# A change to a kernel

A Trainium2 kernel in raw Bass. Each change is traced through the code before it is run; then its result is given, and at the end why.

## The inputs

From the reference program:

~~~python
D_MODEL = 1024
BATCH = 1
SEQ = 512
DEPTH = 1
D_FF = 2816
D_PLE = 256
D_GMLP = D_MODEL
N_SGU_GROUPS = 4
CHUNK = 128
D_POOL = D_MODEL
POOL_WINDOWS = (2, 4, 8, 16)
N_POOL_GROUPS = len(POOL_WINDOWS)
D_IN = 2 * D_GMLP + D_POOL + 2 * D_MODEL
EPS = 1e-6
PLE_DIM = 256
D_MIX = D_MODEL
HEAD_DIM = 64
RMS_EPS = 1e-6
CONV_W = D_MIX // 4
CONV_K = 3
NSA_HEADS = 6
NSA_KV_HEADS = 2
NSA_GROUP = NSA_HEADS // NSA_KV_HEADS
NSA_W = NSA_HEADS * HEAD_DIM
NSA_KV_W = NSA_KV_HEADS * HEAD_DIM
CMP_BLOCK = 32
CMP_STRIDE = 16
SLC_BLOCK = 64
SLC_TOPK = 16
WIN = 512
Q_BLOCK = 128
FORCE_SCORE = 1e4
DIL_PAIRS = ((128, 1), (512, 4), (2048, 16))
DIL_HEADS_PER_PAIR = 2
DIL_HEADS = DIL_HEADS_PER_PAIR * len(DIL_PAIRS)
DIL_W = DIL_HEADS * HEAD_DIM
DIL_BLOCK = 128
IN_SIZES = ((CONV_W,) * 4
            + (NSA_W,) + (NSA_KV_W,) * 6
            + (NSA_HEADS * 3, NSA_W)
            + (DIL_W,) * 4)
D_IN_2 = sum(IN_SIZES)
_drawn_inputs = setup_inputs
def setup_inputs(seed=0):
    out = dict(first_inputs(seed))
    for name, value in second_inputs(seed + 1).items():
        if name != "x":
            out[name + "_2"] = value
    return out
def setup_inputs(seed=0):
    import zlib
    import numpy as np
    out = dict(_drawn_inputs(seed))
    spreads = {}
    factors = {'ffn1_pre_g': 4.346,
     'ffn1_post_g': 6.114,
     'mix_pre_g': 3.965,
     'sgu_norm_g': 23.774,
     'sgu_b': 8.0,
     'pool_scale': 6.094,
     'mix_post_g': 4.649,
     'ffn2_pre_g': 7.28,
     'ffn2_post_g': 8.0,
     'ple_pre_g': 8.0,
     'ple_post_g': 5.193,
     'norm_mix_2': 3.697,
     'conv_b_2': 34.098,
     'cmp_pe_2': 3.257,
     'p_2': 4.297,
     'w_ple_gate_2': 6.116,
     'w_ple_proj_2': 4.275}
    for name, (base, spread) in spreads.items():
        noise = np.random.default_rng([zlib.crc32(name.encode()), seed]).standard_normal(out[name].shape)
        drawn = base * np.exp(spread * noise) if base else spread * noise
        out[name] = __import__('jax').numpy.asarray(drawn.astype(out[name].dtype))
    for name, factor in factors.items():
        out[name] = (out[name] * factor).astype(out[name].dtype)
    return out
~~~

## The kernel

This version passes the check below. Parts that the changes do not touch are left out, as marked.

~~~python
from contextlib import ExitStack
import concourse.bass as bass
from concourse import mybir
F32 = mybir.dt.float32
F32R = mybir.dt.float32r
BF16 = mybir.dt.bfloat16
ALU = mybir.AluOpType
ACT = mybir.ActivationFunctionType
AX = mybir.AxisListType.X
T = 512
D = 1024
FF = 2816
KD = D // 128
NEG = -1.0e30
EPS = 1e-6
NRAW = 3
NSPLIT = 3
AHEAD = 2
# ... lines 19 to 21 left out
class Queue:
    def __init__(self, sem):
        self.sem, self.count, self.items, self.met = sem, 0, [], {}
    def put(self, make, *after, inc=True):
        waits = []
        for tok in flat(after):
            key = tok[0].name
            if self.met.get(key, 0) < tok[1]:
                self.met[key] = tok[1]
                waits.append(tok)
        self.items.append((waits, make, self.sem if inc else None))
# ... lines 33 to 36 left out
    def run(self, eng):
        for waits, make, sem in self.items:
# ... lines 39 to 41 left out
            if sem is not None:
# ... lines 43 to 51 left out
def now(*toks):
    last = {}
    for s, v in flat(toks):
        if s.name not in last or last[s.name][1] < v:
            last[s.name] = (s, v)
    return list(last.values())
class Ring:
    def __init__(self, aps):
        self.aps, self.free, self.at = aps, [[] for _ in aps], 0
    def take(self):
        i = self.at % len(self.aps)
        self.at += 1
        return i, self.aps[i], self.free[i]
class Operand:
    def __init__(self, hi, lo, first=0):
        self.hi, self.lo, self.first = hi, lo, first
# ... lines 68 to 73 stand in the diff
        def sem(name):
            return ctx.enter_context(nc.semaphore(name))
        base, top = 16512, 229344
        place = {"at": base}
        def at(name, shape, dt, offset):
            return nc.alloc_sbuf_tensor_at(name, shape, dt, offset=offset)
# ... lines 80 to 88 left out
        h, _ = sb("h", [128, KD, T], F32)
        xh, _ = sb("xh", [128, KD, T], F32R)
        xl, _ = sb("xl", [128, KD, T], F32R)
# ... lines 92 to 96 left out
        raw, _ = sb("raw", [128, NRAW, 1024], F32)
        whi, _ = sb("whi", [128, NSPLIT, 1024], F32R)
        wlo, _ = sb("wlo", [128, NSPLIT, 1024], F32R)
        act_t, _ = sb("act_t", [128, 4, T], F32)
        tmp_t, _ = sb("tmp_t", [128, 4, T], F32)
        sq_t, _ = sb("sq_t", [128, 2, T], F32)
        rpre, _ = sb("rpre", [128, T], F32)
        rtok, _ = sb("rtok", [128, 4], F32)
        m_o = place["at"]
        place["at"] += 12 * 1024
        vnt, _ = sb("vnt", [128, 4, 256], F32)
        ident, _ = sb("ident", [128, 128], F32)
        identb, _ = sb("identb", [128, 128], BF16)
        ones, _ = sb("ones", [128, 128], F32)
        cols, _ = sb("cols", [128, 104], F32)
        half, _ = sb("half", [128, 16], F32)
        mcaus, _ = sb("mcaus", [128, 128], BF16)
        mband, _ = sb("mband", [128, 2, 128], BF16)
        md4, _ = sb("md4", [128, 2, 128], BF16)
        md16, _ = sb("md16", [128, 2, 128], BF16)
        mcmp, _ = sb("mcmp", [128, 4, 31], F32)
        eps, _ = sb("eps", [128, 1], F32)
        inv, _ = sb("inv", [128, 16], F32)
        gates, _ = sb("gates", [128, 4, 18], F32)
        mv, _ = sb("mv", [128, 4, 2], F32)
        bnst, _ = sb("bnst", [128, 4, 2, 6], F32)
        lnr, _ = sb("lnr", [128, 4], F32)
# ... lines 124 to 127 left out
        emb = at("emb", [128, 4, T], F32, ah_o)
# ... lines 129 to 136 left out
        dq = at("dq", [128, 3, T], F32, bh_o + 14336)
# ... lines 138 to 157 left out
        G = [ctx.enter_context(nc.psum_tensor(f"G{i}", [128, T], F32)) for i in range(4)]
        X = [ctx.enter_context(nc.psum_tensor(f"X{i}", [128, T], F32)) for i in range(4)]
        gfree = [[] for _ in range(4)]
        xfree = [[] for _ in range(4)]
        pe, dve, sca, pool, sp = (Queue(sem(n)) for n in ("s_pe", "s_dve", "s_act", "s_pool", "s_sp"))
# ... lines 163 to 165 left out
        def load(q, dst, src, *after, waits=1):
            n_sem[0] += 1
            s = sem(f"s_ld{n_sem[0]}")
            q.put(lambda e: e.dma_start(dst, src).then_inc(s, 16), *after, inc=False)
            return (s, 16)
        def mm(o, lhs, rhs, start, stop, *after, inc=False):
            return pe.put(lambda e: e.matmul(o, lhs, rhs, start=start, stop=stop), *after, inc=inc)
        def tr(o, i, idn, *after, inc=False):
            return pe.put(lambda e: e.transpose(o, i, idn), *after, inc=inc)
        def act(o, i, fn, *after, **kw):
            return sca.put(lambda e: e.activation(o, i, fn, **kw), *after)
        def copy(q, o, i, *after):
            if q is sca:
                return act(o, i, ACT.Copy, *after)
            return q.put(lambda e: e.tensor_copy(o, i), *after)
        def tt(q, o, i0, i1, op, *after):
            return q.put(lambda e: e.tensor_tensor(o, i0, i1, op), *after)
        def stt(o, i0, s, i1, op0, op1, *after):
            return dve.put(lambda e: e.scalar_tensor_tensor(o, i0, s, i1, op0, op1), *after)
        def ts(q, o, i, s1, s2, op0, op1, *after):
            if s2 is None:
                return q.put(lambda e: e.tensor_scalar(o, i, s1, None, op0), *after)
            return q.put(lambda e: e.tensor_scalar(o, i, s1, s2, op0, op1), *after)
        def red(o, i, op, *after, **kw):
            return dve.put(lambda e: e.tensor_reduce(o, i, AX, op, **kw), *after)
        def rec(o, i, *after):
            return dve.put(lambda e: e.reciprocal(o, i), *after)
        acts = Ring([act_t[:, i, :] for i in range(4)])
        tmps = Ring([tmp_t[:, i, :] for i in range(4)])
        sqs = Ring([sq_t[:, i, :] for i in range(2)])
        units = []
        split_done, pe_done = [], []
# ... lines 198 to 200 left out
        def add_units(pieces_of, nk, wid):
            first = len(units)
# ... lines 203 to 205 left out
        def plain(w, parts, row0=0):
# ... lines 207 to 214 left out
        def send(j):
            pieces, nk, wid = units[j]
            s = j % NRAW
            after = split_done[j - NRAW] if j >= NRAW else []
            v = raw[:, s, 0:nk * wid].rearrange("p (k c) -> p k c", k=nk)
            for p0, p1, k0, n, o, c, src in pieces:
                dst = v[p0:p1, k0:k0 + n, o:o + c] if o is not None else c(v[p0:p1, k0])
                sp.put(lambda e, dst=dst, src=src: e.dma_start(dst, src).then_inc(raw_sem[s], 16), after, inc=False)
                raw_count[s] += 16
            raw_tok.append((raw_sem[s], raw_count[s]))
        def split(j):
            pieces, nk, wid = units[j]
            n = nk * wid
            r, d = j % NRAW, j % NSPLIT
            used = pe_done[j - NSPLIT] if j >= NSPLIT else None
            hi = act(whi[:, d, 0:n], raw[:, r, 0:n], ACT.Copy, raw_tok[j], used)
# ... lines 231 to 241 stand in the diff
                try:
                    next(background[0])
                    return
                except StopIteration:
                    background.pop(0)
# ... lines 247 to 284 stand in the diff
        at_bank = [0]
        def gemm_tile(n):
            b = at_bank[0] % 2
            at_bank[0] += 1
            ahead(n)
            d = n % NSPLIT
            for k in range(KD):
                for wi, xi in ((0, 0), (0, 1), (1, 0)):
                    w, x = (whi, wlo)[wi][:, d, k * 128:(k + 1) * 128], (XO.hi, XO.lo)[xi][:, k, :]
                    s, e = k == 0 and wi + xi == 0, k == KD - 1 and wi == 1
                    t = mm(G[b][:, :], w, x, s, e, split_done[n], XO.ready[k], gfree[b] if s else None, inc=e)
                if k % 2:
                    pump()
            pe_done.append(t)
# ... lines 299 to 301 left out
        def split_tile(i, t, tok, x, k):
            hi = act(x.hi[:, k, :], t, ACT.Copy, tok, x.war[k])
            lo = tt(dve, x.lo[:, k, :], t, x.hi[:, k, :].bitcast(F32), ALU.subtract, hi, x.war[k])
# ... lines 305 to 307 left out
        XO, AO, BO = Operand(xh, xl), Operand(ah, al), Operand(bh, bl)
        PO = Operand(bh, bl, 4)
        A = a
        plan = {}
        def ffn_units(name, wg, wu, wd):
            for hf, (g0, g1) in enumerate(((0, 6), (6, 11))):
# ... lines 314 to 320 left out
                for c in range(2):
                    plan[name, "dn", hf, c] = add_units(plain(wd, [(c * 512, c * 512 + 512)], g0 * 256),
                                                        2 * (g1 - g0), 512)
        def two(name, w, nk, c0=0):
            for c in range(2):
                plan[name, c] = add_units(plain(w, [(c0 + c * 512, c0 + c * 512 + 512)]), nk, 512)
        def inter(names):
            for c in range(2):
                for name, w, nk, c0 in names:
                    plan[name, c] = add_units(plain(w, [(c0 + c * 512, c0 + c * 512 + 512)]), nk, 512)
        ffn_units("ffn1", A["ffn1_w_gate"][0], A["ffn1_w_up"][0], A["ffn1_w_down"][0])
        win = A["w_in"][0]
        two("v", win, KD, D)
        two("u", win, KD, 0)
        two("c", win, KD, 2 * D)
        inter([("ga", win, KD, 3 * D), ("oa", A["w_out_a"][0], KD, 0)])
# ... lines 337 to 343 stand in the diff
        for name, parts in (("dq", [(2578, 2962)]), ("dk", [(2962, 3346)]), ("dv", [(3346, 3730)]),
                            ("vg", [(1792, 1920), (2048, 2194)])):
            plan[name] = add_units(plain(w2, parts), KD, sum(c1 - c0 for c0, c1 in parts))
        def column(*parts):
            o, got = 0, []
            for c0, c1 in parts:
                got.append((0, 128, 0, KD, o, c1 - c0, w2[:, c0:c1].rearrange("(k p) c -> p k c", p=128)))
                o += c1 - c0
            units.append((got, KD, 128))
            return len(units) - 1
# ... lines 354 to 394 left out
        def col(name, m):
            return cols[:, colat[name] + m:colat[name] + m + 1]
# ... lines 397 to 399 left out
        k_ones = pool.put(lambda e: e.memset(ones[:, :], 1.0))
        k_eps = pool.put(lambda e: e.memset(eps[:, :], EPS))
        k_g = tr(X[2][:, 0:8], grow, ident[0:8, 0:8], g_tok, k_id, inc=True)
        k_cols = copy(dve, cols[:, 0:8], X[2][:, 0:8], k_g)
        xfree[2] = [k_cols]
        tmps.free[3] = [k_g]
        def lo(k):
            XO.ready[k] = [stt(XO.lo[:, k, :], h[:, k, :], col("ffn1_pre_g", k), XO.hi[:, k, :].bitcast(F32), ALU.mult,
                               ALU.subtract, XO.ready[k])]
        h_tok = [None] * KD
        for k in range(KD):
            b = (0, 1)[k % 2]
            for i in range(4):
                t = tr(X[b][:, i * 128:(i + 1) * 128], xrow[:, i, k * 128:(k + 1) * 128], ident[:, :],
                       x_tok[k // 2], k_id, xfree[b], inc=(i == 3))
            h_tok[k] = copy(dve, h[:, k, :], X[b][:, :], t)
            xfree[b] = [h_tok[k]]
            XO.ready[k] = [act(XO.hi[:, k, :], h[:, k, :], ACT.Copy, h_tok[k], k_cols, scale=col("ffn1_pre_g", k))]
            if k:
                lo(k - 1)
            if k in (1, 3, 5):
                split(k // 2)
        lo(KD - 1)
        f_tok = [[t] for _ in range(KD)]
        hs = [h[:, m, :] for m in range(KD)]
        fs = [f[:, m, :] for m in range(KD)]
        def sqrt_soon():
# ... lines 427 to 433 stand in the diff
                    self.k_acc = act(self.acc, tile, ACT.Square, tok, fr)
                    return
                i, s, fr = sqs.take()
# ... lines 437 to 541 stand in the diff
                        gfree[p] = [k]
                        k1 = act(s, s, ACT.Silu, k)
                        i, t, fr = tmps.take()
                        k = tt(dve, t, G[2 + p][:, :], rpre[:, :], ALU.mult, done[2 + p], fr)
                        gfree[2 + p] = [k]
                        k = tt(pool, t, t, s, ALU.mult, k1, k)
                        acts.free[si] = [k]
                        split_tile(i, t, k, *hid(2 * (g - g0) + p))
# ... lines 550 to 578 stand in the diff
                for k in range(self.n):
                    (self.p if k < 8 else self.q).war[k % 8] = self.war[k]
        class Pair:
            def __init__(self, p, q):
                self.p, self.q = p, q
            def __getitem__(self, at):
                return self.p[at] if at[1] < 8 else self.q[:, at[1] - 8, :]
        k_idb = k_inv = k_mc = k_mb = k_md = k_cm = k_half = k_wst = sgb_t = pw_t = None
        def prepare():
            nonlocal k_idb, k_inv, k_mc, k_mb, k_md, k_cm, k_half, k_wst, sgb_t, pw_t, k_cols
            ti, rows, fr = tmps.take()
# ... lines 590 to 607 left out
            k_cols = copy(dve, cols[:, :], X[2][:, 0:104], k_g)
            xfree[2] = [k_cols]
            tmps.free[ti] = [k_g]
            k_half = [ts(dve, half[:, 8 * n:8 * n + 8], cols[:, colat[w]:colat[w] + 8], 0.5, None, ALU.mult, None,
# ... lines 612 to 630 left out
            for n, (d, md) in enumerate(((4, md4), (16, md16))):
# ... lines 632 to 637 left out
                kp = mm(X[3][:, n * 128:n * 128 + 128], oh, oh, True, True, ko, inc=True)
                mt = scr[:, 0, 128 + n * 128:256 + n * 128]
                kd = ts(dve, mt, X[3][:, n * 128:n * 128 + 128], -1.0, -NEG, ALU.add, ALU.mult, kp)
                k0 = copy(pool, md[:, 0, :], mt, kd)
                k_md.append(pool.put(lambda e, md=md, mt=mt: e.affine_select(
                    out=md[:, 1, :], in_=mt, pattern=[[-1, 128]], channel_multiplier=1, **keep), kd))
                xfree[3] = [kd]
            for k in range(4):
                BO.war[k] = now(t, k_md, k_cm, kp)
            yield
        background.append(prepare())
        st = ffn("ffn1", first_stats(), 0, "mix_pre_g", pumps=(3,))
# ... lines 650 to 656 stand in the diff
                gfree[i] = [v_tok[i][c]]
                k_bn = dve.put(lambda e, i=i, c=c, v=v: e.bn_stats(bnst[:, i, c, :], v), v_tok[i][c])
        rtok_free[0] = now(rtok_free, v_tok)
        for i in range(4):
            k_ag = dve.put(lambda e, i=i: e.bn_aggr(mv[:, i, :], bnst[:, i, :, :]), k_bn)
        k = act(lnr[:, :], mv[:, :, 1], ACT.Sqrt, k_ag, k_eps, bias=eps[:, 0:1])
        k_lr = rec(lnr[:, :], lnr[:, :], k)
        for i in range(4):
            k_ln[i] = ts(dve, vtok[:, i, :], vtok[:, i, :], mv[:, i, 0:1], lnr[:, i:i + 1], ALU.subtract, ALU.mult,
                         k_lr, v_tok[i])
        def sgu(j, si, u, k_u):
# ... lines 668 to 671 left out
            ti, s, fr = tmps.take()
# ... lines 673 to 682 left out
        for c in range(2):
            done = gemm(plan["u", c], XO, 4, pumps=(1, 3))
            drain_background()
            for m in range(4):
                j = 4 * c + m
                si, u, fr = acts.take()
# ... lines 689 to 691 left out
        def pooled(gi):
# ... lines 693 to 698 left out
            for n in range(2):
                di = 2 * gi + n
                ti, s, fr = tmps.take()
# ... lines 702 to 710 left out
        def windows(c):
            for m in range(4):
# ... lines 713 to 715 left out
                lo, src, k = 0, cpad[:, m, :], [k_c[m], k_csum[0]]
# ... lines 717 to 727 left out
            if c:
                k_cend.append(k4)
            yield
        for c in range(2):
            done = gemm(plan["c", c], XO, 4, pumps=(1, 3))
            drain_background()
            if c == 0:
                k_pad = pool.put(lambda e: e.memset(cpad[:, :, 0:16], 0.0), k_sgu)
                k_c = [k_pad] * 4
            for m in range(4):
                k_c[m] = tt(dve, cpad[:, m, 16:528], G[m][:, :], rpre[:, :], ALU.mult, st.k, done[m], k_c[m], k_sgu)
                gfree[m] = [k_c[m]]
# ... lines 740 to 775 stand in the diff
        def use_a(j, ps, s, toks):
            y_tok[j] = tt(dve, fs[j], ps, s, ALU.mult, toks, k_cend, k_sgu)
            return y_tok[j]
        def use_b(j, ps, s, toks):
            ti, t, fr = tmps.take()
            k0 = tt(dve, t, ps, s, ALU.mult, toks, fr)
            k = tt(pool, t, t, fs[j], ALU.add, k0, y_tok[j])
            f_tok[j] = [k]
            tmps.free[ti] = None
            later.append(lambda: split_tile(ti, t, k, AO, j))
# ... lines 786 to 802 stand in the diff
                    t = tr(X[3][:, i * 128:(i + 1) * 128], prow[:, i, k * 128:(k + 1) * 128], ident[:, :],
                           k_p, xfree[3], inc=(i == 3))
                ti, s, fr = tmps.take()
                kc = copy(dve, s, X[3][:, :], t, fr)
                xfree[3] = [kc]
                PO.war[4 + k] = now(*after)
                split_tile(ti, s, kc, PO, 4 + k)
                yield
# ... lines 811 to 837 stand in the diff
            for m, d in enumerate(dst):
                got.append(stt(d, G[m][:, :], scale[m] if scale else 1.0, rpre[:, :], ALU.mult, ALU.mult, st.k, done[m],
# ... lines 840 to 846 stand in the diff
        k_dv = []
        for i in range(4):
            k_dv.append(act(dv[:, i, :], G[i][:, 0:384], ACT.Copy, done[i], k_b2, st.rt, scale=rtok[:, i:i + 1]))
            gfree[i] = [k_dv[i]]
        ptrs = Ring([ptr[:, i, :] for i in range(3)])
        prbs = Ring([prb[:, i, :] for i in range(4)])
        for r_ in (ptrs, prbs):
            r_.free = [now(f_tok) for _ in r_.aps]
        n_stat = [0]
        k_stat = [pool.put(lambda e: e.memset(stat[:, :], 0.0), f_tok)]
# ... lines 857 to 861 left out
        class Bank:
            def __init__(self, ap, free, i):
                self.ap, self.of, self.i = ap, free, i
# ... lines 865 to 877 left out
        def qk(q, k, k0, i, masks, nm, den, *after):
# ... lines 879 to 882 left out
            for mi, (o, mw, m) in enumerate(masks):
                t = mm(bank.ap[:, o:o + mw], identb[:, :], m, False, mi == len(masks) - 1,
                       k_idb, k_mc, k_mb, k_md, inc=(mi == len(masks) - 1))
# ... lines 886 to 890 left out
        def turn_p(pi, p, nb, k, q):
            bank = turn("t", t_banks)
            for b in range(nb):
                t = tr(bank.ap[:, b * 128:(b + 1) * 128], p[:, b * 128:(b + 1) * 128], ident[:, :], k, bank.free,
                       inc=(b == nb - 1))
            prbs.free[pi] = [t]
            ti, o, fr = ptrs.take()
# ... lines 898 to 1112 left out
        done = gemm(plan["vg"], XO, 4, by_token=True, pumps=(1, 3))
# ... lines 1114 to 1118 left out
        rtok_free[0] = now(rtok_free, k_dv, k_v, k_gt)
# ... lines 1120 to 1127 left out
        for (name, m), n in tiles_in:
# ... lines 1129 to 1139 left out
            elif name == "h":
                u, cv = cac[:, m, :], ccv[:, m, :]
                w = lambda n, m=m: cols[:, colat["conv_w_2"] + 2 * n + m:colat["conv_w_2"] + 2 * n + m + 1]
                si, s, fr = acts.take()
# ... lines 1144 to 1150 left out
            else:
                si, s, fr = acts.take()
                kept[name, m] = (si, s, store_tile(n, s, fr))
                acts.free[si] = [kept[name, m][2]]
            for last_tile, other, first in ((("z", 1), "h", 0), (("dz", 2), None, 5)):
                if (name, m) == last_tile:
# ... lines 1157 to 1159 left out
                    for j, ((si, s, _), k) in enumerate(sil):
                        ti, t, fr = tmps.take()
# ... lines 1162 to 1165 left out
        drain_background()
# ... lines 1167 to 1169 left out
        for c in range(2):
            done = gemm(plan["out2", c], AO, 4, pumps=(3,) if c else (), ks=out2_k)
            for m in range(4):
                j = 4 * c + m
                h_tok[j] = tt(dve, hs[j], G[m][:, :], hs[j], ALU.add, done[m], h_tok[j])
                gfree[m] = [h_tok[j]]
                split_tile(None, hs[j], h_tok[j], XO, j)
        drain_background()
        k_att = now(f_tok, ptrs.free, prbs.free)
        class Final(Sums):
            def __init__(self):
                Sums.__init__(self)
                self.gained = []
            def tile(self, j):
                if j < 4:
                    self.gather(hs[j], h_tok[j])
                else:
                    self.add(hs[j], h_tok[j], j == KD - 1, sqs if j < 6 else acts)
# ... lines 1188 to 1194 stand in the diff
            k0 = tt(dve, t, ps, s, ALU.mult, tk, fr)
            h_tok[j] = tt(dve if j > 5 else pool, hs[j], hs[j], t, ALU.add, k0, h_tok[j], XO.ready[j])
            tmps.free[ti] = [h_tok[j]]
            last.tile(j)
            return k0
        gated("pg2", "pp2", PO, use_p2, None, hooks=({}, last.hooks()), soon=True)
        last.factor()
        orow = out[0].rearrange("(i p) c -> p i c", p=128)
        banks = [(X[1], xfree, 1), (X[2], xfree, 2), (X[3], xfree, 3)] + [(G[i], gfree, i) for i in range(4)]
        for n in range(8):
            hf, i = n // 4, n % 4
# ... lines 1206 to 1215 left out
            sp.put(lambda e, i=i, hf=hf, r=r: e.dma_start(orow[:, i, hf * 512:hf * 512 + 512], r).then_inc(s_out, 16), k,
                   inc=False)
# ... lines 1218 to 1240 left out
def kernel(**inputs):
# ... lines 1242 to 1252 left out
    for i, (shape, dtype) in enumerate(_OUTS):
        dt = _mybir.dt.from_np(_np.dtype(dtype))
        outs.append(nc.dram_tensor(f"out_{i}_dram", shape, dt, kind="ExternalOutput").ap())
# ... lines 1256 to 1258 left out
~~~

## The check

Each version is built for the chip and then run in the instruction-level simulator with its race detector on. The run must end, and the outputs must be finite and agree with the reference within bounds. A version can fail by a data race, a semaphore race, a deadlock, NaN or inf, wrong values, a read of memory that it has not written, or a refusal by the build. The simulator fills memory that was never written with NaN and refuses most reads of bytes that still belong to an earlier tile.

## Change 1, to the kernel above

~~~diff
--- before.py
+++ after.py
@@ -68,6 +68,7 @@
         n = hi.shape[1]
         self.ready = [[] for _ in range(n)]
         self.war = [[] for _ in range(n)]
+        self.part = [[None, None] for _ in range(n)]
 def two_blocks(nc, a, out):
     ctx = ExitStack()
     with ctx:
@@ -231,11 +232,13 @@
             lo = tt(dve, wlo[:, d, 0:n], raw[:, r, 0:n], whi[:, d, 0:n].bitcast(F32), ALU.subtract, hi, raw_tok[j], used)
             split_done.append([hi, lo])
         def ahead(n):
-            while len(split_done) <= min(n + AHEAD, len(units) - 1):
+            while len(split_done) <= min(n + AHEAD, len(units) - 1) and len(split_done) - NSPLIT < len(pe_done):
                 while sent[0] <= min(len(split_done) + NRAW - 1, len(units) - 1):
                     send(sent[0])
                     sent[0] += 1
                 split(len(split_done))
+        def ahead_one():
+            ahead(len(split_done) - AHEAD)
         background = []
         def pump():
             while background:
@@ -247,38 +250,60 @@
         def drain_background():
             while background:
                 pump()
-        def gemm(group, x, tiles, by_token=False, order=None, pumps=(), hooks=None, ks=None):
+        halves = (0, 1)
+        def packed(m, hf):
+            return 2 * hf + m // 2, G[2 * hf + m // 2][:, 256 * (m % 2):256 * (m % 2) + 256]
+        def gemm(group, x, tiles, by_token=False, order=None, pumps=(), hooks=None, ks=None, steps=None, parts=None):
             first, nk, wid = group
             done = [None] * tiles
             order = order or list(range(tiles))
-            for u in range(0, nk, 2):
-                n = first + u // 2
-                ahead(n)
+            steps = steps or [(ui, None) for ui in range((nk + 1) // 2)]
+            for si, (ui, hf) in enumerate(steps):
+                u, n = 2 * ui, first + ui
+                if hf is None:
+                    ahead(n)
+                else:
+                    while len(split_done) <= n:
+                        ahead_one()
                 d = n % NSPLIT
                 kn = min(2, nk - u)
+                ms = [m for m in order if m // 2 == hf] if by_token and hf is not None else order
+                cs = slice(0, T) if by_token or hf is None else slice(256 * hf, 256 * hf + 256)
                 tok = None
-                for ti, m in enumerate(order):
-                    for kk in range(kn):
+                for ti, m in enumerate(ms):
+                    for kk, th in [(kk, th) for th in (halves if parts is not None and hf is None else (hf,))
+                                   for kk in range(kn)]:
                         k = ks[u + kk] if ks else u + kk
                         wv = [w[:, d, kk * wid:(kk + 1) * wid] for w in (whi, wlo)]
                         xv = [v[:, x.first + k, :] for v in (x.hi, x.lo)]
+                        ready = x.ready[x.first + k] if hf is None else x.part[x.first + k][hf]
                         for wi, xi in ((0, 0), (0, 1), (1, 0)):
+                            s, e = u + kk == 0 and wi + xi == 0, u + kk == nk - 1 and wi == 1
+                            b = m
+                            lhs, rhs = None if by_token else wv[wi][:, m * 128:(m + 1) * 128], xv[xi]
                             if by_token:
-                                o, lhs, rhs = G[m][:, 0:wid], xv[xi][:, m * 128:(m + 1) * 128], wv[wi]
+                                o, lhs, rhs = G[m][:, 0:wid], rhs[:, m * 128:(m + 1) * 128], wv[wi]
+                            elif parts is not None:
+                                b, o = packed(m, th)
+                                rhs = rhs[:, 256 * th:256 * th + 256]
+                                begin, stop = s and m % 2 == 0, e and m % 2 == 1
                             else:
-                                lhs = wv[wi][:, m * 128:(m + 1) * 128]
-                                o, rhs = G[m][:, :], xv[xi]
-                            s, e = u + kk == 0 and wi + xi == 0, u + kk == nk - 1 and wi == 1
-                            inc = (kk == kn - 1 and wi == 1) and (u + kk == nk - 1 or ti == tiles - 1)
-                            tok = mm(o, lhs, rhs, s, e, split_done[n], x.ready[x.first + k],
-                                     gfree[m] if s else None, inc=inc)
+                                o, rhs = G[m][:, cs], rhs[:, cs]
+                            if parts is None:
+                                begin, stop = s and (by_token or not hf), e and (by_token or hf is None)
+                            inc = (kk == kn - 1 and wi == 1) and (u + kk == nk - 1 or ti == len(ms) - 1)
+                            tok = mm(o, lhs, rhs, begin, stop, split_done[n], ready, gfree[b] if begin else None,
+                                     inc=inc)
                             if e:
                                 done[m] = tok
+                                if parts is not None:
+                                    parts[m, th] = tok
                     if ti in pumps:
                         pump()
-                    if hooks and (u, ti) in hooks:
-                        hooks[u, ti]()
-                pe_done.append(tok)
+                    if hooks and (si, ti) in hooks:
+                        hooks[si, ti]()
+                if not any(v == ui for v, _ in steps[si + 1:]):
+                    pe_done.append(tok)
             for k in range(nk):
                 x.war[x.first + k] = [pe_done[-1]]
             return done
@@ -337,7 +362,7 @@
         inter([("gb", win, KD, 4 * D), ("ob", A["w_out_b"][0], KD, 0)])
         two("wo", A["w_o"][0], KD)
         ffn_units("ffn2", A["ffn2_w_gate"][0], A["ffn2_w_up"][0], A["ffn2_w_down"][0])
-        for name, c in (("pp", 0), ("pg", 0), ("pg", 1), ("pp", 1)):
+        for name, c in (("pg", 0), ("pp", 0), ("pp", 1), ("pg", 1)):
             w, nk = (A["ple_w_proj"][0], 2) if name == "pp" else (A["ple_w_gate"][0], KD)
             plan[name, c] = add_units(plain(w, [(c * 512, c * 512 + 512)]), nk, 512)
         w2 = A["w_in_2"][0]
@@ -427,7 +452,7 @@
             act(lnr[:, 0:1], eps[:, 0:1], ACT.Sqrt, k_eps)
         class Sums:
             def __init__(self):
-                self.first, self.acc, self.k_acc = True, None, None
+                self.acc, self.k_acc = None, None
             def gather(self, tile, tok):
                 if self.acc is None:
                     self.ai, self.acc, fr = acts.take()
@@ -437,105 +462,159 @@
                 k = act(s, tile, ACT.Square, tok, fr)
                 self.k_acc = tt(pool, self.acc, self.acc, s, ALU.add, k, self.k_acc)
                 sqs.free[i] = [self.k_acc]
-            def gathered(self, last=False):
-                acts.free[self.ai] = [self.total(self.acc, self.k_acc, last)]
+            def gathered(self):
+                acts.free[self.ai] = [self.total(self.acc, self.k_acc, True, False)]
             def add(self, tile, tok, last=False, ring=sqs):
                 i, s, fr = ring.take()
-                ring.free[i] = [self.total(s, act(s, tile, ACT.Square, tok, fr), last)]
-            def total(self, s, k, last):
-                for i in range(4):
-                    self.t = mm(X[0][:, i:i + 1], s[:, i * 128:(i + 1) * 128], ones[:, 0:1], self.first and i == 0,
-                                last and i == 3, k, k_ones, xfree[0] if self.first else None, inc=(i == 3))
-                self.first = False
-                return self.t
-            def factor(self):
-                k = act(rtok[:, :], X[0][:, 0:4], ACT.Sqrt, self.t, k_eps, rtok_free[0], bias=eps[:, 0:1],
+                ring.free[i] = [self.total(s, act(s, tile, ACT.Square, tok, fr), False, last)]
+            def total(self, s, k, first, last, toks=(0, 1, 2, 3), off=0):
+                for i in toks:
+                    t = mm(X[0][:, i:i + 1], s[:, (i - off) * 128:(i - off + 1) * 128], ones[:, 0:1],
+                           first and i == toks[0], last and i == toks[-1], k, k_ones, xfree[0] if first else None,
+                           inc=(i == toks[-1]))
+                self.t = t
+                return t
+            def factor(self, toks=(0, 1, 2, 3)):
+                r = rtok[:, toks[0]:toks[-1] + 1]
+                k = act(r, X[0][:, toks[0]:toks[-1] + 1], ACT.Sqrt, self.t, k_eps, rtok_free[0], bias=eps[:, 0:1],
                         scale=1.0 / D)
                 xfree[0] = [k]
-                self.rt = rec(rtok[:, :], rtok[:, :], k)
-                rtok_free[0] = [self.rt]
-            def diagonal(self):
-                self.si, self.s, fr = sqs.take()
-                self.dg = []
-                for i in range(4):
+                self.rt = rec(r, r, k)
+                rtok_free[0] = now(rtok_free, self.rt)
+            def diagonal(self, toks=(0, 1, 2, 3)):
+                self.si, self.s, fr = tmps.take()
+                self.dg = {}
+                for i in toks:
                     o, r = self.s[:, i * 128:(i + 1) * 128], rtok[:, i:i + 1]
                     if i % 2:
-                        self.dg.append(act(o, ident[:, :], ACT.Copy, self.rt, fr, scale=r))
+                        self.dg[i] = act(o, ident[:, :], ACT.Copy, self.rt, fr, scale=r)
                     else:
-                        self.dg.append(ts(dve, o, ident[:, :], r, None, ALU.mult, None, self.rt, fr))
-                rtok_free[0] = now(self.dg)
-            def spread(self):
-                for i in range(4):
-                    t = mm(X[1][:, i * 128:(i + 1) * 128], ones[:, :], self.s[:, i * 128:(i + 1) * 128], True, True,
-                           self.dg[i], xfree[1], inc=(i == 3))
-                sqs.free[self.si] = [t]
+                        self.dg[i] = ts(dve, o, ident[:, :], r, None, ALU.mult, None, self.rt, fr)
+                rtok_free[0] = now(rtok_free, list(self.dg.values()))
+            def spread(self, toks=(0, 1, 2, 3), b=1):
+                for i in toks:
+                    t = mm(X[b][:, i * 128:(i + 1) * 128], ones[:, :], self.s[:, i * 128:(i + 1) * 128], True, True,
+                           self.dg[i], xfree[b], inc=(i == toks[-1]))
+                tmps.free[self.si] = [t]
                 return t
         rtok_free = [None]
         class Stats(Sums):
             def tile(self, m):
                 self.gather(hs[m], h_tok[m])
-            def hooks(self):
+            def hooks(self, before=None):
                 def last():
-                    self.gathered(True)
+                    acts.free[self.ai] = [self.total(self.acc, self.k_acc, True, True)]
                     self.factor()
                     self.diagonal()
                 def end():
                     t = self.spread()
                     self.k = copy(dve, rpre[:, :], X[1][:, :], t)
                     xfree[1] = [self.k]
-                return {(6, 0): last, (6, 2): end}
-        def operand_hi(m, gain, tok):
-            XO.ready[m] = [act(XO.hi[:, m, :], hs[m], ACT.Copy, tok, k_cols, XO.war[m], scale=gain)]
-        def operand_lo(m, gain):
-            k = stt(XO.lo[:, m, :], hs[m], gain, XO.hi[:, m, :].bitcast(F32), ALU.mult, ALU.subtract, XO.ready[m],
-                    XO.war[m])
-            XO.ready[m] = [k]
+                if before is None:
+                    return {(3, 0): last, (3, 2): end}
+                return {**before.then_hooks(), (6, 0): last, (6, 2): end}
         def first_stats():
             st = Stats()
             for m in range(KD):
                 st.tile(m)
+            st.steps, st.interleave = None, st.hooks()
             return st
+        HALVES = ((0, 1), (2, 3))
         class Post(Sums):
-            def __init__(self):
+            def __init__(self, gain, then):
                 Sums.__init__(self)
-                self.toks = [None] * KD
-                self.between = lambda: None
-            def tile(self, j, tok):
-                self.toks[j] = tok
-                if j < 4:
-                    self.gather(fs[j], tok)
-                else:
-                    self.add(fs[j], tok, j == KD - 1, sqs if j < 6 else acts)
-            def hooks(self):
-                return {(6, 0): self.gathered}
-            def end(self, gain, then):
-                self.factor()
-                self.diagonal()
-                k = self.spread()
-                st = Stats()
-                for m in range(KD):
-                    s = stt(fs[m], fs[m], gain(m), X[1][:, :], ALU.mult, ALU.mult, k, self.toks[m], k_half)
-                    h_tok[m] = tt(dve, hs[m], hs[m], fs[m], ALU.add, s, h_tok[m])
-                    f_tok[m] = [h_tok[m]]
-                    operand_hi(m, col(then, m), h_tok[m])
-                    st.tile(m)
-                    if m == 0:
-                        self.between()
-                    if m:
-                        operand_lo(m - 1, col(then, m - 1))
-                    if m == 4:
-                        ahead(len(split_done) - AHEAD)
-                operand_lo(KD - 1, col(then, KD - 1))
-                xfree[1] = [s]
+                self.gain, self.then = gain, then
+                self.toks, self.parts, self.done = {}, {}, {}
+                self.h, self.hi, self.st = {}, {}, Stats()
+            def early(self, j, tok):
+                self.gather(fs[j], tok)
+                self.toks[j, 0] = self.toks[j, 1] = tok
+            def steps(self, n):
+                return [(u, None) for u in range(n - 2)] + [(u, hf) for hf in range(2) for u in (n - 2, n - 1)]
+            def hooks(self, n, take):
+                def part(m, hf):
+                    tok = take(m, hf, slice(256 * hf, 256 * hf + 256), self.done[m | 1, hf])
+                    self.toks[4 + m, hf] = tok
+                    ring = sqs if m < 2 else acts
+                    i, s, fr = ring.take()
+                    k = act(s[:, 0:256], fs[4 + m][:, 256 * hf:256 * hf + 256], ACT.Square, tok, fr)
+                    ring.free[i] = None
+                    self.parts[m, hf] = (ring, i, s, k)
+                def two_parts(m, hf):
+                    part(m - 1, hf)
+                    part(m, hf)
+                def ready():
+                    self.k_r = [self.spread(HALVES[0]), None]
+                    self.update(0, 0)
+                return {(n - 1, 1): lambda: two_parts(1, 0), (n - 1, 3): lambda: two_parts(3, 0),
+                        (n, 1): lambda: self.sums(0), (n + 1, 0): ready, (n + 1, 1): lambda: two_parts(1, 1),
+                        (n + 1, 3): lambda: two_parts(3, 1)}
+            def sums(self, hf):
+                toks = HALVES[hf]
+                t = self.total(self.acc, self.k_acc, True, False, toks)
+                if hf:
+                    acts.free[self.ai] = [t]
+                for m in range(4):
+                    ring, i, s, k = self.parts[m, hf]
+                    ring.free[i] = [self.total(s, k, False, m == 3, toks, toks[0])]
+                self.factor(toks)
+                self.diagonal(toks)
+            def update(self, m, hf):
+                c = slice(256 * hf, 256 * hf + 256)
+                k = stt(fs[m][:, c], fs[m][:, c], self.gain(m), X[1 + hf][:, c], ALU.mult, ALU.mult, self.k_r[hf],
+                        self.toks[m, hf], k_half)
+                xfree[1 + hf] = [k]
+                k = self.h[m, hf] = tt(dve, hs[m][:, c], hs[m][:, c], fs[m][:, c], ALU.add, k, h_tok[m])
+                self.hi[m, hf] = act(XO.hi[:, m, c], hs[m][:, c], ACT.Copy, k, k_cols, XO.war[m],
+                                     scale=col(self.then, m))
+                if hf:
+                    h_tok[m] = now(self.h[m, 0], k)
+                    f_tok[m] = h_tok[m]
+                    self.st.tile(m)
+            def low(self, m, hf):
+                c = slice(256 * hf, 256 * hf + 256)
+                k = stt(XO.lo[:, m, c], hs[m][:, c], col(self.then, m), XO.hi[:, m, c].bitcast(F32), ALU.mult,
+                        ALU.subtract, self.hi[m, hf], XO.war[m])
+                XO.part[m][hf] = [k]
+                if hf:
+                    XO.ready[m] = now(XO.part[m][0], k)
+            def end(self):
+                for m in range(1, 5):
+                    self.update(m, 0)
+                    self.low(m - 1, 0)
+                    if m == 2:
+                        ahead_one()
+                st = self.st
+                st.steps = [(u, hf) for hf in range(2) for u in range(3)] + [(3, None)]
+                st.interleave = st.hooks(self)
                 return st
-        def ffn(name, st, post_n, then, pumps=(), fill=None):
+            def then_hooks(self):
+                def first():
+                    self.sums(1)
+                    self.update(5, 0)
+                    self.low(4, 0)
+                def second():
+                    self.k_r[1] = self.spread(HALVES[1], 2)
+                    for m in (6, 7):
+                        self.update(m, 0)
+                        self.low(m - 1, 0)
+                    self.low(7, 0)
+                def third():
+                    ahead_one()
+                    for m in range(KD):
+                        self.update(m, 1)
+                        if m:
+                            self.low(m - 1, 1)
+                    self.low(7, 1)
+                return {(0, 1): first, (1, 0): second, (1, 1): third}
+        def ffn(name, st, post_n, then, pumps=()):
             hid = lambda i: (AO, i) if i < 8 else (BO, i - 8)
             toks = [None] * KD
-            post = Post()
+            post = Post(lambda m: half[:, 8 * post_n + m:8 * post_n + m + 1], then)
             for hf, (g0, g1) in enumerate(((0, 6), (6, 11))):
                 for g in range(g0, g1):
-                    done = gemm(plan[name, "gu", g], XO, 4, order=[0, 2, 1, 3], hooks=st.hooks() if g == 0 else None,
-                                pumps=pumps if g else ())
+                    done = gemm(plan[name, "gu", g], XO, 4, order=[0, 2, 1, 3],
+                                **(dict(hooks=st.interleave, steps=st.steps) if g == 0 else dict(pumps=pumps)))
                     for p in range(2):
                         si, s, fr = acts.take()
                         k = tt(dve, s, G[p][:, :], rpre[:, :], ALU.mult, st.k, done[p], fr)
@@ -550,29 +629,31 @@
                 nk = 2 * (g1 - g0)
                 both = Both(AO, BO, nk)
                 for c in range(2):
-                    done = gemm(plan[name, "dn", hf, c], both, 4, hooks=post.hooks() if hf and c else None)
                     if hf and c:
                         sqrt_soon()
-                    def take(m, hf=hf, c=c, done=done):
+                        def take(m, h_, cs, tok):
+                            b, o = packed(m, h_)
+                            gfree[b] = [tt(dve, fs[4 + m][:, cs], o, fs[4 + m][:, cs], ALU.add, tok, toks[4 + m])]
+                            return gfree[b][0]
+                        gemm(plan[name, "dn", hf, c], both, 4, steps=post.steps(g1 - g0), parts=post.done,
+                             hooks=post.hooks(g1 - g0, take))
+                        continue
+                    done = gemm(plan[name, "dn", hf, c], both, 4)
+                    for m in range(4):
                         j = 4 * c + m
                         if hf == 0:
                             toks[j] = act(fs[j], G[m][:, :], ACT.Copy, done[m], f_tok[j])
                         else:
                             toks[j] = tt(dve, fs[j], G[m][:, :], fs[j], ALU.add, done[m], toks[j])
+                            post.early(j, toks[j])
                         gfree[m] = [toks[j]]
-                        if hf:
-                            post.tile(j, toks[j])
-                    if fill and hf and c:
-                        fill(take, post)
-                    else:
-                        for m in range(4):
-                            take(m)
                 both.close()
-            return post.end(lambda m: half[:, 8 * post_n + m:8 * post_n + m + 1], then)
+            return post.end()
         class Both:
             def __init__(self, p, q, n):
                 self.p, self.q, self.n, self.first = p, q, n, 0
                 self.ready = p.ready + q.ready
+                self.part = [[r, r] for r in self.ready]
                 self.war = [None] * 16
                 self.hi, self.lo = Pair(p.hi, q.hi), Pair(p.lo, q.lo)
             def close(self):
@@ -650,7 +731,8 @@
         k_ln = [None] * 4
         v_tok = [[None, None] for _ in range(4)]
         for c in range(2):
-            done = gemm(plan["v", c], XO, 4, by_token=True, hooks=st.hooks() if c == 0 else None)
+            done = gemm(plan["v", c], XO, 4, by_token=True,
+                        **(dict(hooks=st.interleave, steps=st.steps) if c == 0 else {}))
             for i in range(4):
                 v = vtok[:, i, c * 512:(c + 1) * 512]
                 v_tok[i][c] = act(v, G[i][:, :], ACT.Gelu_apprx_tanh, done[i], f_tok, st.rt, scale=rtok[:, i:i + 1])
@@ -740,36 +822,35 @@
             background.append(windows(c))
         pools = [pooled(gi) for gi in range(4)]
         y_tok = [None] * KD
+        def gate_tiles(gname, c, st, **kw):
+            done = gemm(plan[gname, c], XO, 4, pumps=() if kw else (1, 3), **kw)
+            drain_background()
+            sg = []
+            for m in range(4):
+                si, s, fr = acts.take()
+                if st:
+                    k = tt(dve, s, G[m][:, :], rpre[:, :], ALU.mult, st.k, done[m], fr)
+                    gfree[m] = [k]
+                    k = act(s, s, ACT.Sigmoid, k)
+                else:
+                    k = act(s, G[m][:, :], ACT.Sigmoid, done[m], fr)
+                    gfree[m] = [k]
+                sg.append((si, s, k))
+            return sg
         def gated(gname, oname, x, use, st, hooks=({}, {}), soon=False):
             for c in range(2):
-                done = gemm(plan[gname, c], XO, 4, pumps=(1, 3), hooks=hooks[c])
-                drain_background()
-                sg = []
-                for m in range(4):
-                    si, s, fr = acts.take()
-                    if st:
-                        k = tt(dve, s, G[m][:, :], rpre[:, :], ALU.mult, st.k, done[m], fr)
-                        gfree[m] = [k]
-                        k = act(s, s, ACT.Sigmoid, k)
-                    else:
-                        k = act(s, G[m][:, :], ACT.Sigmoid, done[m], fr)
-                        gfree[m] = [k]
-                    sg.append((si, s, k))
+                sg = gate_tiles(gname, c, st, **(dict(hooks=hooks[c]) if hooks[c] else {}))
                 if pools:
                     background.extend(pools[0:2])
                     del pools[0:2]
-                done = None
-                if (oname, c) != ("pp", 0):
-                    done = gemm(plan[oname, c], x, 4, pumps=(3,))
+                done = gemm(plan[oname, c], x, 4, pumps=(3,))
                 drain_background()
                 if soon and c == 1:
                     sqrt_soon()
                 for m in range(4):
                     si, s, k = sg[m]
-                    k = use(4 * c + m, G[m][:, :] if done else None, s, [k, done and done[m]])
-                    if done:
-                        gfree[m] = [k]
-                    acts.free[si] = [k]
+                    gfree[m] = [use(4 * c + m, G[m][:, :], s, [k, done[m]])]
+                    acts.free[si] = gfree[m]
                 while later:
                     later.pop(0)()
         later = []
@@ -786,17 +867,19 @@
             return k0
         gated("ga", "oa", AO, use_a, st)
         gated("gb", "ob", BO, use_b, st)
-        post = Post()
-        for c in range(2):
-            done = gemm(plan["wo", c], AO, 4, hooks=post.hooks() if c else None)
-            if c:
-                sqrt_soon()
-            for m in range(4):
-                j = 4 * c + m
-                k = copy(dve, fs[j], G[m][:, :], done[m], f_tok)
-                gfree[m] = [k]
-                post.tile(j, k)
-        st = post.end(lambda m: col("mix_post_g", m), "ffn2_pre_g")
+        post = Post(lambda m: col("mix_post_g", m), "ffn2_pre_g")
+        done = gemm(plan["wo", 0], AO, 4)
+        for m in range(4):
+            gfree[m] = [copy(dve, fs[m], G[m][:, :], done[m], f_tok)]
+            post.early(m, gfree[m][0])
+        sqrt_soon()
+        def take_o(m, h_, cs, tok):
+            b, o = packed(m, h_)
+            gfree[b] = [copy(dve, fs[4 + m][:, cs], o, tok, f_tok)]
+            return gfree[b][0]
+        AO.part = [[r, r] for r in AO.ready]
+        gemm(plan["wo", 1], AO, 4, steps=post.steps(4), parts=post.done, hooks=post.hooks(4, take_o))
+        st = post.end()
         def embed(k_p, *after):
             for k in range(2):
                 for i in range(4):
@@ -811,27 +894,32 @@
             BO.war[6] = BO.war[7] = [t]
         k_p = load(pool, prow[:, :, :], A["p"][0, 0].rearrange("(i p) c -> p i c", p=128), now(BO.war))
         background.append(embed(k_p, now(BO.war)))
+        st = ffn("ffn2", st, 1, "ple_pre_g", pumps=(3,))
+        post = Post(lambda m: col("ple_post_g", m), "norm_mix_2")
+        sg = gate_tiles("pg", 0, st, hooks=st.interleave, steps=st.steps)
         k_e = [None] * 4
-        def project(take, post):
-            take(0)
-            take(1)
-            done = gemm(plan["pp", 0], PO, 4, hooks={(0, 0): lambda: [take(2), take(3)]})
-            def store_e():
-                for m in range(4):
-                    k_e[m] = act(emb[:, m, :], G[m][:, :], ACT.Copy, done[m])
+        for c in range(2):
+            done = gemm(plan["pp", c], PO, 4)
+            for m in range(4):
+                if c:
+                    k_e[m] = act(emb[:, m, :], G[m][:, :], ACT.Copy, done[m], now(AO.war))
                     gfree[m] = [k_e[m]]
-            post.between = store_e
-        st = ffn("ffn2", st, 1, "ple_pre_g", pumps=(3,), fill=project)
-        post = Post()
-        def use_p(j, ps, s, tk):
-            if ps is None:
-                ps = emb[:, j, :]
-            k = tt(dve, fs[j], ps, s, ALU.mult, tk, f_tok, k_e)
-            post.tile(j, k)
+                else:
+                    si, s, k = sg[m]
+                    gfree[m] = [tt(dve, fs[m], G[m][:, :], s, ALU.mult, k, done[m], f_tok)]
+                    acts.free[si] = gfree[m]
+                    post.early(m, gfree[m][0])
+        def take_p(m, h_, cs, tok):
+            ti, s, fr = tmps.take()
+            b, o = packed(m, h_)
+            gfree[b] = [tt(dve, s[:, cs], o, rpre[:, cs], ALU.mult, tok, st.k, fr)]
+            k = act(s[:, cs], s[:, cs], ACT.Sigmoid, gfree[b])
+            k = tt(dve, fs[4 + m][:, cs], emb[:, m, cs], s[:, cs], ALU.mult, k, k_e[m], f_tok)
+            tmps.free[ti] = [k]
             return k
-        gated("pg", "pp", PO, use_p, st, hooks=(st.hooks(), post.hooks()), soon=True)
-        AO.war = [now(AO.war, post.toks) for _ in range(KD)]
-        st = post.end(lambda m: col("ple_post_g", m), "norm_mix_2")
+        gemm(plan["pg", 1], XO, 4, steps=post.steps(4), parts=post.done, hooks=post.hooks(4, take_p))
+        AO.war = [now(AO.war, list(post.toks.values())) for _ in range(KD)]
+        st = post.end()
         k_b2 = now(PO.war, BO.war, AO.war)
         def store(done, dst, *after, scale=None):
             got = []
@@ -840,7 +928,7 @@
                                *after))
                 gfree[m] = [got[-1]]
             return got
-        k_dq = store(gemm(plan["dq"], XO, 3, hooks=st.hooks()), [dq[:, m, :] for m in range(3)], k_b2,
+        k_dq = store(gemm(plan["dq"], XO, 3, hooks=st.interleave, steps=st.steps), [dq[:, m, :] for m in range(3)], k_b2,
                      scale=[0.125] * 3)
         k_dk = store(gemm(plan["dk"], XO, 3), [dk[:, m, :] for m in range(3)], k_b2)
         done = gemm(plan["dv"], XO, 4, by_token=True)
@@ -1188,7 +1276,7 @@
                 self.gained.append(ts(dve if j == KD - 1 else pool, fs[j], hs[j], col("norm_final_2", j), None, ALU.mult,
                                       None, h_tok[j], k_att))
             def hooks(self):
-                return {(6, 0): self.gathered}
+                return {(3, 0): self.gathered}
         last = Final()
         def use_p2(j, ps, s, tk):
             ti, t, fr = tmps.take()
~~~

### Trace

1. Hunks in order.
- Operand gains `self.part`, two tokens per k.
- `ahead` gains a bound against `pe_done`; `ahead_one` is new.
- `gemm` takes `steps` (unit, token half) and `parts` (two tiles packed into one G bank); hooks are keyed by step index.
- Unit order becomes pg0, pp0, pp1, pg1.
- `Sums` loses `self.first`. `total`, `factor`, `diagonal` and `spread` take token lists; the diagonal moves from `sqs` to `tmps`.
- `Stats.hooks` moves to steps 3 or 6. `Post` is rewritten in halves with X[0], X[1], X[2].
- `ffn`, v, `gated`, wo, ple and dq are adapted. `Final.hooks` becomes `(3, 0)`.

2. Can the builder spin in `while len(split_done) <= n: ahead_one()`? For Stats steps (0,0),(1,0),(2,0),(0,1),(1,1),(2,1),(3,None), all `first` earlier units are in `pe_done`. Splitting first+2 needs first+2-3 < first, which is true. Unit first+3 needs `len(pe_done)` above first, reached after step 3. For Post with n=5 the steps are (0,N),(1,N),(2,N),(3,0),(4,0),(3,1),(4,1). Splitting unit 4 needs first+1 < first+3, which holds. `pe_done` is appended only when no later step has that `ui`, so the order stays unit order. For ordinary units, n+2-3 < n leaves the old behaviour. Every wait names a token already emitted on an in-order queue, so no cycle forms.

3. Does packing break the written bits? At u=0, m=0, th=0 starts bank 0 columns 0..255 and th=1 starts bank 2. m=1 has `begin` false and writes columns 256..511, whose bits m=0's start cleared, so its first write overwrites and later ones add. m=2 and m=3 do the same in banks 1 and 3. The Trainium skill's PSUM page permits this: one start per bank, later groups on disjoint columns. The `gfree[b]` wait sits on the even tile, and the odd tile follows it on PE. In Stats steps hf=0 starts `G[m][:, 0:256]`, hf=1 does not start, and (3,None) adds over 512 columns. By token, each m starts its own bank once, since `m // 2 == hf` picks it once.

4. Does DVE read a bank while PE writes it? Hook (n-1,1) takes tiles 0 and 1 with `self.done[m | 1, hf]`, so both wait for tile 1, the last writer of bank 0. PE then writes banks 1, 2 and 3. Hook (n-1,3) covers bank 1, (n+1,1) bank 2 and (n+1,3) bank 3. Those tokens exist: `e` implies `inc`, and `parts[m, th] = tok` precedes the hook. `gfree[b]` ends as the odd tile's token, later on the same DVE queue.

5. Are the half operands ready when issued? `ready()` does update(0,0). `end` does updates 1..4 and lows 0..3. Step 0 reads k 0,1 and step 1 reads k 2,3. `first` at (0,1) does update 5, low 4; `second` at (1,0) does updates 6,7 and lows 5,6,7. Step 2 reads k 4,5, both set. `third` at (1,1) fills half 1 before step 3 reads it, and sets `XO.ready` for step 6. dq has three tiles, so ti 2 exists; v half steps have ti 0 and 1, which those hooks use.

6. Ring question: `part` sets `ring.free[i] = None`. acts has 4 slots. With the accumulator at a, half 0 takes a+1 and a+2; half 1 takes a+3 and then a again, while the accumulator is not yet released. Is acc destroyed? `part` writes only `s[:, 0:256]`; `sums(1)` reads acc with toks (2,3) and off 0, columns 256..511. The remaining danger is `sums(0)`, whose matmuls read columns 0..255. The Square into slot a waits on the DVE take, which waits on `done[3,1]`, a PE matmul issued after `sums(0)`. The TensorE page says matmuls complete in program order, so the write comes after the reads. Then `sums(1)` sets `acts.free[self.ai]` and the part's later total overwrites it. Stats takes a+1, released in `sums(0)`. sqs: half 0 releases in `sums(0)`, before half 1 takes; half 1 releases in `first`, before `third` gathers. This aliasing is tight but ordered.

7. The diagonal in tmps: between `diagonal` and `spread` nothing takes tmps, since these gemms have no pumps; `take_p` frees its slot itself. `spread` then sets `tmps.free[self.si]`.

8. X[0]: `sums(1)` starts on column 2 and clears the bank's bits, but columns 0,1 were complete and `xfree[0] if first` waits for factor's read. X[1] is read by half-0 updates through m=7; `xfree[1]` holds the last before Stats spreads there. X[2] is guarded by `xfree[2]`. `rtok_free` accumulates the diagonal readers, so factor rewrites rtok after them.

9. In-place `fs` update: could a Square still be reading? `stt` waits `self.k_r[hf]`, which follows totals that wait all squares of that half, including `k_acc`. The `fs` halves are disjoint columns.

10. pg1 is the sharp one: its gemm reads XO, while `ready()` inside it writes `XO.hi[:, 0, 0:256]` with an older `XO.war[0]`. Unit 0 is read only at step 0. The write waits on a DVE chain that waits on the spread matmul emitted at step 5, after every step-0 matmul on PE. Ordered. The other XO updates come in `end` and in the hooks after it, once `x.war` is renewed.

11. ple: sg holds four acts slots; `acts.free[si] = gfree[m]` precedes `post.early`, so acc reuses slot 0 with its reader known. `emb` is written after `now(AO.war)` and read by `take_p` after `k_e[m]`; AO.war then absorbs `post.toks`. The pumps of ffn2's gemms finish embed before pp reads PO, and `drain_background` in `gate_tiles` would run any rest. Unit order matches use: pg0, pp0, pp1, pg1.

12. `Both.part` and `AO.part` are snapshots taken after the ready tokens exist. XO.part for pg1 comes from ffn2's Post. `h_tok[m]` becomes a list; users pass it through flattened waits. `flat` is left out, but `put` already receives None and lists. `k_half` comes from prepare, pumped about 40 times during the gu gemms before the first update.

13. `Final.gathered()` totals with first=True at step 3 of pg2 c=1, before tiles 4..7 add; `add` closes with last. The last-stage gemm merely loses its pumps, and a drain follows. Operands: one PSUM input per DVE instruction, fp32 out, 256-column matmuls within a bank.

14. Weighing: no fault was met. The riskiest access is the Square of tile 3 half 1 into the accumulator's own slot, closed by `s[:, 0:256]` together with the wait on `self.done[m | 1, hf]`; next is update(0,0) inside pg1, closed by the spread token. Left-out lines carry a small residual risk. The forecast is a pass.

Verdict before the run: it passes the check (chance of passing: 86 in 100).

### Result

The version passed the check.

## Why change 1 passed

A near version failed with a data race:

~~~text
PsumBankConflict: PSUM bank conflict (core 0): DVE READ(G0) and the earlier PE WRITE(G0) both use PSUM bank 0, partitions 0-31, and nothing orders them: the earlier instruction is PE instruction #1690 and engine DVE is only synchronized with PE instructions through #1686.
Prior Instruction I-8134 :  PE Matmult out=[dt.float32@G0_set+256:[[512, 128], [1, 256]]] in=[dt.float32r@bh_54_set+512:[[4096, 128], [1, 256]], dt.float32r@whi_58_set+2688:[[3072, 128], [1, 128]]] start_tensor_calc=False stop_tensor_calc=False tile_size=(128, 128) tile_position=(0, 0) 
[cut]
~~~

From that version to this one:

~~~diff
--- before.py
+++ after.py
@@ -534,5 +534,5 @@
             def hooks(self, n, take):
                 def part(m, hf):
-                    tok = take(m, hf, slice(256 * hf, 256 * hf + 256), self.done[m, hf])
+                    tok = take(m, hf, slice(256 * hf, 256 * hf + 256), self.done[m | 1, hf])
                     self.toks[4 + m, hf] = tok
                     ring = sqs if m < 2 else acts
~~~

The easiest place to break was the packed bank. `packed(m, hf)` puts tiles m=0 and m=1 of one half into the same G bank, columns 0..255 and 256..511. In the last unit of a half PE finishes tile 0, then writes tile 1 into that bank. Hook `(n - 1, 1)` then runs `two_parts(1, 0)`, whose first `take` reads tile 0's columns.

`tok = take(m, hf, slice(256 * hf, 256 * hf + 256), self.done[m | 1, hf])` makes that DVE read wait for tile 1's stopping matmul, the bank's last PE writer.

The near version waits on `self.done[m, hf]`, tile 0's token only. Its message shows this: a DVE read of G0 against PE instruction #1690, a matmul to `G0_set+256`, the odd tile's columns, with DVE synchronized only through #1686. The columns are disjoint, yet the conflict stands.

The deciding rule is on the PSUM skill page: two engines must not touch one bank and 32-partition quadrant at once, at whatever address. The message applies the same rule. The page reports measured collision errors and wrong reads on trn2, so the near version would likely harm a chip run; not run.

The trace in hindsight. The forecast was right. Step 4 decided it: both takes "wait for tile 1, the last writer of bank 0", exactly the wait the near version lacks. Step 14 ranked the accumulator-slot Square first but cited the same `self.done[m | 1, hf]`.

Step 13's "The last-stage gemm merely loses its pumps" holds for the gemm it speaks of, `pg2` with c=1: `gate_tiles` drops pumps where hooks are passed, and `drain_background()` follows; the `oname` gemm keeps `pumps=(3,)`.

Step 12's "pumped about 40 times" fits ten gu gemms of four steps with one pump each, but that `prepare` sets `k_half` within them is not shown, since parts of it are left out; the step also rests on the unseen `flat`. The pass settles, for the simulator, the doubts about slot reuse, the X banks and readiness of halves.

To carry over. When a change packs two matmul tiles into one PSUM bank, check that every other engine's access to either tile waits for the last matmul into that bank and quadrant, not just for its own tile's, unless the later matmuls there wait for that access.
